# A change to a kernel

A Trainium2 kernel in raw Bass. Each change is traced through the code before it is run; then its result is given, and at the end why.

## The inputs

From the reference program:

~~~python
D_MODEL = 2048
BATCH = 1
SEQ = 256
DEPTH = 1
MIX_WIDTH = D_MODEL
POOL_WIDTH = MIX_WIDTH // 2
POOL_WINDOWS = (2, 4, 8, 16)
POOL_GROUP = POOL_WIDTH // len(POOL_WINDOWS)
FOX_WIDTH = MIX_WIDTH - POOL_WIDTH
FOX_HEADS = 8
FOX_HEAD_DIM = FOX_WIDTH // FOX_HEADS
Q_BLOCK = 128
IN_COLS = POOL_WIDTH + 3 * FOX_WIDTH + FOX_HEADS
N_MEM = 256
XATTN_HEADS = 4
XATTN_HEAD_DIM = D_MODEL // XATTN_HEADS
PEER_HEADS = 8
PEER_KEYS = 128
PEER_EXPERTS = PEER_KEYS * PEER_KEYS
PEER_QUERY_DIM = 256
PEER_HALF = PEER_QUERY_DIM // 2
PEER_TOPK = 16
PEER_TOKEN_CHUNK = 128
EPS = 1e-6
kernel_name = "hymba_pool_fox_peer_layer"
_drawn_inputs = setup_inputs
def setup_inputs(seed: int = 0) -> dict:
    key = jax.random.key(seed)
    ks = jax.random.split(key, 24)
    n = jax.random.normal
    D = D_MODEL
    f32 = jnp.float32
    return {
        "x": n(ks[0], (BATCH, SEQ, D), f32),
        "mem": n(ks[1], (BATCH, N_MEM, D), f32),
        "mix_norm": 1.0 + 0.05 * n(ks[2], (DEPTH, D), f32),
        "w_in": n(ks[3], (DEPTH, D, IN_COLS), f32) * D ** -0.5,
        "b_forget": 3.0 + 0.1 * n(ks[4], (DEPTH, FOX_HEADS), f32),
        "pool_w": n(ks[5], (DEPTH, len(POOL_WINDOWS), POOL_GROUP, POOL_GROUP), f32) * POOL_GROUP ** -0.5,
        "pool_scale": 1.0 + 0.1 * n(ks[6], (DEPTH, POOL_WIDTH), f32),
        "w_out": n(ks[7], (DEPTH, MIX_WIDTH, D), f32) * MIX_WIDTH ** -0.5,
        "xattn_norm": 1.0 + 0.05 * n(ks[8], (DEPTH, D), f32),
        "mem_norm": 1.0 + 0.05 * n(ks[9], (DEPTH, D), f32),
        "xattn_wq": n(ks[10], (DEPTH, D, D), f32) * D ** -0.5,
        "xattn_wk": n(ks[11], (DEPTH, D, D), f32) * D ** -0.5,
        "xattn_wv": n(ks[12], (DEPTH, D, D), f32) * D ** -0.5,
        "xattn_wo": n(ks[13], (DEPTH, D, D), f32) * D ** -0.5,
        "peer_norm": 1.0 + 0.05 * n(ks[14], (DEPTH, D), f32),
        "peer_wq": n(ks[15], (DEPTH, D, PEER_HEADS * PEER_QUERY_DIM), f32) * D ** -0.5,
        "peer_sub_keys": n(ks[16], (DEPTH, PEER_HEADS, 2, PEER_KEYS, PEER_HALF), f32) * PEER_HALF ** -0.5,
        "peer_u": n(ks[17], (DEPTH, PEER_EXPERTS, D), f32) * D ** -0.5,
        "peer_v": n(ks[18], (DEPTH, PEER_EXPERTS, D), f32) * 0.3,
        "final_norm": 1.0 + 0.05 * n(ks[19], (D,), f32),
    }
def setup_inputs(seed=0):
    import zlib
    import numpy as np
    out = dict(_drawn_inputs(seed))
    spreads = {}
    factors = {'b_forget': 24.424, 'xattn_norm': 5.683, 'mem_norm': 4.429, 'peer_norm': 6.705}
    for name, (base, spread) in spreads.items():
        noise = np.random.default_rng([zlib.crc32(name.encode()), seed]).standard_normal(out[name].shape)
        drawn = base * np.exp(spread * noise) if base else spread * noise
        out[name] = __import__('jax').numpy.asarray(drawn.astype(out[name].dtype))
    for name, factor in factors.items():
        out[name] = (out[name] * factor).astype(out[name].dtype)
    return out
~~~

## The kernel

This version passes the check below. Parts that the changes do not touch are left out, as marked.

~~~python
import concourse.bass as bass
from concourse import mybir
from contextlib import ExitStack
class Steps:
    def __init__(self, engine, semaphore, passed=None):
        self.engine, self.semaphore, self.passed, self.n = engine, semaphore, passed, 0
    def __call__(self, instruction, apart=False):
        instruction.then_inc(self.semaphore, 1)
        self.n, self.steps = self.n + 1, self.steps + 1
        self.engine.wait_ge(self.semaphore, self.n)
        if apart:
            self.engine.sem_inc(self.passed, 1)
# ... lines 13 to 23 left out
):
    F32, F32R, BF16, U32 = mybir.dt.float32, mybir.dt.float32r, mybir.dt.bfloat16, mybir.dt.uint32
    ALU, ACT, AX = mybir.AluOpType, mybir.ActivationFunctionType, mybir.AxisListType
    P = 128
    S, D = x.shape[1], x.shape[2]
    TT = S // P
    KT = D // P
    PW = pool_scale.shape[1]
# ... lines 32 to 38 left out
    PH = peer_sub_keys.shape[1]
    KEYS = peer_sub_keys.shape[3]
    TOP = 16
    EPS = 1e-6
    LOW, MASKED = -3.0e38, -1.0e30
    assert TT == 2 and FD == P and XT == 4 and KEYS == P and S == mem.shape[1]
    CW, KC = 512, 2
    CH = KT // KC
    RING = 4
    HALF = CH // 2
    CT = CW // P
    assert HALF == RING
    ITEMS = {}
    at = 0
    for name, cols in (("in", PW + 3 * (D - PW)), ("k", D), ("v", D), ("out", D), ("q", D), ("o", D), ("peer", D)):
        ITEMS[name] = (at, cols // CW)
        at += cols // CW
    LAST = at - 1
# ... lines 57 to 61 left out
    KB = 1024
    at_h, at_t1, at_t2 = base, base + 16 * KB, base + 48 * KB
    at_k, at_v, at_f = base + 80 * KB, base + 96 * KB, base + 120 * KB
    at_raw, at_split, at_small = base + 140 * KB, base + 156 * KB, base + 188 * KB
    small = [at_small]
    def put(name, shape, dt, offset=None):
        size = 4 if dt != BF16 else 2
        for n in shape[1:]:
            size *= n
        if offset is None:
            offset, small[0] = small[0], small[0] + (size + 31) // 32 * 32
        return nc.alloc_sbuf_tensor_at(name, shape, dt, offset=offset)
    h = put("h", [P, TT, D], F32, at_h)
# ... lines 75 to 80 stand in the diff
    inv = put("inv", [P, len(WINDOWS), S], F32, at_t2 + 8 * KB)
    diff = put("diff", [P, len(WINDOWS) * GT, S], F32, at_t2 + 12 * KB)
    sel = put("sel", [FH, FH, P], F32, at_t2 + 20 * KB)
    sel_r = put("sel_r", [FH, FH, P], F32R, at_t2 + 24 * KB)
    cum = put("cum", [FH, S], F32, at_t2 + 28 * KB)
    cum_hi = put("cum_hi", [FH, S], F32R, at_t2 + 29 * KB)
# ... lines 87 to 96 left out
    scores = put("scores", [P, TT, PH * 2 * KEYS], F32, at_v)
# ... lines 98 to 109 left out
    pq = put("pq", [P, 2, CT, S], F32, at_f)
# ... lines 111 to 123 left out
    G_MIX, G_MEM, G_X, G_PEER, G_POOL = 0, KT, 2 * KT, 3 * KT, 4 * KT
# ... lines 125 to 129 left out
    rstd = put("rstd", [P, TT], F32)
# ... lines 131 to 157 left out
    idx_u = put("idx_u", [P, 2, TOP], U32)
    idx_v = put("idx_v", [P, 2, TOP], U32)
# ... lines 160 to 165 left out
    w_q_r, w_o_r, w_peer_r = rows(xattn_wq), rows(xattn_wo), rows(peer_wq)
    u_rows, v_rows = peer_u.rearrange("o n d -> (o n) d"), peer_v.rearrange("o n d -> (o n) d")
    with ExitStack() as ctx:
        acc = ctx.enter_context(nc.psum_tensor("acc", [P, 2, 2, CW], F32))
        misc = ctx.enter_context(nc.psum_tensor("misc", [P, 4, CW], F32))
        def sem(name):
            return ctx.enter_context(nc.semaphore(name))
        mem_landed, small_landed, pool_landed = sem("mem_landed"), sem("small_landed"), sem("pool_landed")
        sk_landed, pgain_landed, fgain_landed, out_landed = sem("sk_landed"), sem("pgain_landed"), sem("fgain_landed"), sem("out_landed")
# ... lines 175 to 181 stand in the diff
        normed_ready = [sem(f"normed_ready{t}") for t in range(TT)]
        tr_ready, tr_hi, tr_lo = sem("tr_ready"), sem("tr_hi"), sem("tr_lo")
        f_done, fa_ready, fl_ready, cum_ready = sem("f_done"), sem("fa_ready"), sem("fl_ready"), sem("cum_ready")
        diff_ready, poolT_done = sem("diff_ready"), sem("poolT_done")
        qk_done, qk_read, fneg_ready, fexp_done, fp_ready = sem("qk_done"), sem("qk_read"), sem("fneg_ready"), sem("fexp_done"), sem("fp_ready")
        pT_done, pT_copied, fo_done, fo_hi, fo_lo = sem("pT_done"), sem("pT_copied"), sem("fo_done"), sem("fo_hi"), sem("fo_lo")
        h_copied = sem("h_copied")
# ... lines 189 to 195 stand in the diff
        dot_done, gelu_done, wts_ready, diag_ready, v_used = sem("dot_done"), sem("gelu_done"), sem("wts_ready"), sem("diag_ready"), sem("v_used")
        y_gained, y_rstd = sem("y_gained"), sem("y_rstd")
        y_done, y_added, y_squared, y_var, y_root, y_ready = sem("y_done"), sem("y_added"), sem("y_squared"), sem("y_var"), sem("y_root"), sem("y_ready")
        dve_step, act_step, pool_step, passed = sem("dve_step"), sem("act_step"), sem("pool_step"), sem("passed")
        x_squared, table_ready, zero_ready, v_added, y_scaled = sem("x_squared"), sem("table_ready"), sem("zero_ready"), sem("v_added"), sem("y_scaled")
# ... lines 201 to 204 left out
        HW = CW // 2
        WKC = KC * CW // HW
        FIRST = ITEMS["peer"][0]
        def head_chunk(slot, kt, col, width):
            at = kt * HW + col
            return slot[:, at // CW, at % CW:at % CW + width]
        def xo_bank(u):
            return acc[:, 1, u % 2, :] if u % 4 < 2 else misc[:, u % 4, :]
        PAIRS = KT // 2
# ... lines 214 to 223 stand in the diff
        def _(sp):
            def item(n, w, i, first=False, chunks=range(CH)):
                for j in chunks:
                    if not (first and j < RING):
                        sp.wait_ge((lo_even, lo_odd)[j % 2], n * HALF + (j // 2 - 1))
                    sp.dma_start(raw[:, j % RING, :, :],
                                 w[:, j * KC:(j + 1) * KC, bass.ts(i, CW)]).then_inc(raw_landed[j % RING], 16)
            for t in range(TT):
                sp.dma_start(h[:, t, :], x[0, t * P:(t + 1) * P, :]).then_inc(x_landed[t], 16)
            n0, _ = ITEMS["in"]
# ... lines 234 to 245 left out
            for name, w in (("k", w_k_r), ("v", w_v_r), ("out", w_out_r), ("q", w_q_r)):
                n0, items = ITEMS[name]
                with sp.Fori(0, items) as i:
                    item(i + n0, w, i)
            n0, items = ITEMS["o"]
            item(n0, w_o_r, 0, chunks=range(HALF))
            sp.wait_ge(xpT_done, XH)
            sp.dma_start(skraw[:, :, :], peer_sub_keys[0].rearrange("h c k d -> k (h c) d")).then_inc(sk_landed, 16)
            item(n0, w_o_r, 0, chunks=range(HALF, CH))
            sp.wait_ge(xo_done, 2 * XH)
            sp.dma_start(peer_gain[:, :], peer_norm[0:1, :].to_broadcast([P, D])).then_inc(pgain_landed, 16)
# ... lines 257 to 269 stand in the diff
                for half in range(2):
                    sp.wait_ge((y_scaled, y_ready)[half], c + 1)
                    cols = slice(half * D // 2, (half + 1) * D // 2)
                    sp.dma_start(out[0, c * P:(c + 1) * P, cols], y_out[:, c, cols]).then_inc(out_landed, 16)
            sp.wait_ge(out_landed, 16 * 2 * TT)
        @block.gpsimd
        def _(pool):
# ... lines 277 to 280 left out
            def low_parts(n, half, chunks=None):
                for j in chunks or range(half * HALF, half * HALF + HALF, 2):
                    pool.wait_ge(hi_done, n * CH + (j + 1))
                    nc.gpsimd.tensor_tensor(w_lo[:, j % RING, :, :], raw[:, j % RING, :, :],
                                            w_hi[:, j % RING, :, :].bitcast(F32), ALU.subtract).then_inc(lo_even, 1)
# ... lines 286 to 297 left out
                           allow_small_or_imprecise_dtypes=True).then_inc(consts, 1)
            step(nc.gpsimd.iota(inv[:, 0, :], pattern=[[1, S]], base=1, channel_multiplier=0,
                                allow_small_or_imprecise_dtypes=True))
# ... lines 301 to 309 stand in the diff
                nc.gpsimd.indirect_dma_start(
                    out=u_ring[:, k % 4, :], out_offset=None, in_=u_rows,
                    in_offset=bass.IndirectOffsetOnAxis(ap=idx_u[:, q, k:k + 1], axis=0)).then_inc(u_landed[k % 4], 16)
            def gather_v(g, q, k, fresh=False):
                if not (fresh and k < 4):
                    wait_apart(pool, v_used, g * TOP + (k - 3))
                nc.gpsimd.indirect_dma_start(
                    out=v_ring[:, k % 4, :], out_offset=None, in_=v_rows,
                    in_offset=bass.IndirectOffsetOnAxis(ap=idx_v[:, q, k:k + 1], axis=0)).then_inc(v_landed[k % 4], 16)
            def period(p, q):
                pool.wait_ge(routed, p + 1)
                pool.wait_ge(idx_v_ready, p)
# ... lines 322 to 345 stand in the diff
            pool.wait_ge(idx_v_ready, GROUPS)
            for k in range(TOP):
                if k - 4 in BY_DVE:
                    pool.wait_ge(v_added, BY_DVE.index(k - 4) + 1)
                elif k >= 4:
# ... lines 351 to 357 left out
        def _(act):
            def high_parts(n, half, first=False, chunks=None):
                for j in chunks or range(half * HALF, half * HALF + HALF):
                    act.wait_ge(raw_landed[j % RING], n * (2 * 16) + 16 * (j // RING + 1))
                    if not first:
                        act.wait_ge(chunk_used, n * CH + (j - RING + 1))
                    nc.scalar.activation(w_hi[:, j % RING, :, :], raw[:, j % RING, :, :], ACT.Copy).then_inc(hi_done, 1)
# ... lines 365 to 372 left out
            def pair_hi(pair, bank, hi, kt, gain):
                act.wait_ge(tr_ready, pair + 1)
                for kk in range(2):
                    ins = nc.scalar.activation(hi[:, bass.ds(kt + kk, 1), :], misc[:, bank, kk * S:(kk + 1) * S], ACT.Copy,
                                               scale=gains[:, bass.ds(kt + (gain + kk), 1)])
# ... lines 378 to 427 left out
            for p in range(PAIRS):
                act.wait_ge(tr_ready, PAIR0["mem"] + p + 1)
                for kk in range(2):
                    ins = nc.scalar.activation(t2_hi[:, 2 * p + kk, :], misc[:, p % 4, kk * S:(kk + 1) * S], ACT.Copy,
                                               scale=gains[:, G_MEM + 2 * p + kk:G_MEM + 2 * p + kk + 1])
                ins.then_inc(tr_hi, 1)
            n0, _ = ITEMS["k"]
# ... lines 435 to 437 left out
            for f in range(FH):
                if f == FH // 2:
                    high_parts(n0 + 1, 1)
                for t in range(TT):
                    part = foxs[:, f, t * P:(2 * t + 1) * P]
# ... lines 443 to 455 left out
            n0, items = ITEMS["v"]
# ... lines 457 to 459 left out
            def turn_hi(pair0, i, hi, gain):
                for p in range(2):
                    pair_hi(pair0 + 2 * i + p, 2 * (i % 2) + p, hi, 4 * i + 2 * p, gain)
            def residual_items(name, hi, gain, pair0, squares0):
                n0, items = ITEMS[name]
                for i in range(items):
# ... lines 466 to 472 stand in the diff
            def x_exps(i):
                q = i % 2
                for t in range(TT):
                    act.wait_ge(xneg_ready, i * TT + t + 1)
                    nc.scalar.activation(xp[:, i, t, :], misc[:, 2 * q + t, 0:S], ACT.Exp, bias=xneg[:, q, t:t + 1],
                                         scale=xfac[:, t:t + 1], accum_out=xsum[:, q, t:t + 1]).then_inc(xexp_done, 1)
            residual_items("out", t2_hi, G_X, PAIR0["h1"], 4)
            n0, items = ITEMS["q"]
            for i in range(items):
# ... lines 482 to 484 left out
                else:
                    turn_hi(PAIR0["h1"], ITEMS["out"][1] - 1, t2_hi, G_X)
                    root(3)
                high_parts(n0 + i + 1, 0)
            x_exps(XH - 1)
            for u in range(2 * XH):
# ... lines 491 to 503 stand in the diff
                                     accum_out=exp_sum[:, 0:1]).then_inc(gexp_done, 1)
            def diagonals(g, q, ks=range(TOP), fresh=False):
                act.wait_ge(wts_ready, g + 1)
                for k in ks:
                    if not fresh:
                        act.wait_ge(v_used, g * TOP + (k - 3))
                    nc.scalar.activation(diag[:, k % 4, :], ident[:, :], ACT.Copy, scale=wts[:, q, k:k + 1]).then_inc(diag_ready, 1)
            def gelu(g, q, c):
                act.wait_ge(dot_done, g * TOP + TOP)
                nc.scalar.activation(acts[:, q, :], dots[:, q, :], ACT.Gelu, scale=rstd[:, c:c + 1]).then_inc(gelu_done, 1)
            def period(p, q, c, second=False, last=False):
                if second:
                    diagonals(p - 1, 1 - q, range(4), fresh=True)
                if not last:
                    gate_exp(p + 1)
                diagonals(p - 1, 1 - q, range(4 if second else 0, TOP))
                gelu(p, q, c)
            def finish(c):
                for i in range(4):
# ... lines 523 to 525 left out
                    nc.scalar.activation(junk[:, i % 2, :], y_sum[:, c, i * CW:(i + 1) * CW], ACT.Square,
                                         accum_out=sq[:, c, i:i + 1]).then_inc(y_squared, 1)
                act.wait_ge(y_var, c + 1)
                nc.scalar.activation(rt[:, c:c + 1], ss[:, c:c + 1], ACT.Sqrt).then_inc(y_root, 1)
# ... lines 530 to 539 stand in the diff
                act.wait_ge(rstd_ready, 4)
                for t in range(TT):
# ... lines 542 to 555 stand in the diff
            period(1, 1, 0, second=True)
            for c in range(TT):
                with act.Fori(c * PH // 2 + 1 - c, (c + 1) * PH // 2 - c) as b:
                    period(b * 2, 0, c)
                    period(b * 2 + 1, 1, c)
# ... lines 561 to 570 left out
        def _(dve):
            step = Steps(dve, dve_step, passed=passed)
            def low_parts(n, half, chunks=None):
                for j in chunks or range(half * HALF + 1, half * HALF + HALF, 2):
                    dve.wait_ge(hi_done, n * CH + (j + 1))
                    nc.vector.tensor_tensor(w_lo[:, j % RING, :, :], raw[:, j % RING, :, :],
                                            w_hi[:, j % RING, :, :].bitcast(F32), ALU.subtract).then_inc(lo_odd, 1)
# ... lines 578 to 728 left out
            def fox_low(f):
                kt = PW // P + f
# ... lines 731 to 745 left out
            n0, items = ITEMS["v"]
# ... lines 747 to 753 left out
            def turn_lo(pair0, i, hi, lo, gain):
                for p in range(2):
                    pair_lo(tr_hi, pair0 + 4 + 2 * i + p + 1, 2 * (i % 2) + p, hi, lo, 4 * i + 2 * p, gain)
            def residual_items(name, hi, lo, gain, pair0):
# ... lines 758 to 774 stand in the diff
                        step(nc.vector.tensor_tensor(hn[:, :, i * CW:(i + 1) * CW], hs[:, i % 2, :, :],
                                                     peer_gain[:, i * CW:(i + 1) * CW].unsqueeze(1).to_broadcast([P, TT, CW]), ALU.mult))
            def x_max(i):
                q = i % 2
                for t in range(TT):
                    dve.wait_ge(xs_done, i * TT + t + 1)
                    step(nc.vector.tensor_reduce(xmax[:, q, t:t + 1], misc[:, 2 * q + t, 0:S], AX.X, ALU.max))
                    nc.vector.tensor_scalar(xneg[:, q, t:t + 1], xmax[:, q, t:t + 1], xfac[:, t:t + 1], -1.0,
                                            ALU.mult, ALU.mult).then_inc(xneg_ready, 1)
# ... lines 784 to 791 left out
            n0, items = ITEMS["q"]
# ... lines 793 to 818 left out
                x_turned(hd)
            for u in range(2 * XH - 4, 2 * XH):
# ... lines 821 to 837 stand in the diff
                    for row in rows[:-1]:
                        op(*row)
                    step(op(*rows[-1]), apart=apart)
                each(lambda values, left, maxima, places: nc.vector.max(maxima[:, 0:8], values), True)
                for values, left, maxima, places in rows:
                    nc.vector.max_index(places[:, 0:8], maxima[:, 0:8], values)
# ... lines 844 to 855 stand in the diff
                nc.vector.tensor_scalar(neg_best[:, :], best[:, 0:1], -1.0, None, ALU.mult).then_inc(nbest_ready, 1)
                nc.vector.tensor_scalar(ab[:, 0, :], pos[:, :], 4, None, ALU.logical_shift_right)
                step(nc.vector.tensor_scalar(ab[:, 1, :], pos[:, :], TOP - 1, None, ALU.bitwise_and))
                step(nc.vector.tensor_tensor(hot[:, :, :, :].rearrange("p a k i -> p (a k) i"),
                                             ab[:, :, :].rearrange("p a k -> p (a k)").unsqueeze(2).to_broadcast([P, 2 * TOP, TOP]),
                                             iota[:, :].unsqueeze(1).to_broadcast([P, 2 * TOP, TOP]), ALU.is_equal))
                step(nc.vector.tensor_tensor(hot[:, :, :, :], hot[:, :, :, :],
                                             top_at[:, :, :].unsqueeze(2).to_broadcast([P, 2, TOP, TOP]), ALU.mult))
                step(nc.vector.tensor_reduce(picked[:, :, :], hot[:, :, :, :], AX.X, ALU.add))
                nc.vector.scalar_tensor_tensor(idx_u[:, q, :], picked[:, 0, :], float(KEYS), picked[:, 1, :],
                                               ALU.mult, ALU.add).then_inc(routed, 1)
            def gates(g, q):
                dve.wait_ge(gexp_done, g + 1)
                step(nc.vector.reciprocal(exp_rec[:, :], exp_sum[:, :]))
                step(nc.vector.tensor_scalar(gate[:, q, :], exps[:, :], exp_rec[:, 0:1], None, ALU.mult))
            ROUTE_STEPS = 1 + 4 + 1 + 4 + 4 + 2
            def weights(g, q, fresh=False):
                dve.wait_ge(gelu_done, g + 1)
                if not fresh:
                    dve.wait_ge(diag_ready, g * TOP - (TOP - 1))
                nc.vector.tensor_tensor(wts[:, q, :], acts[:, q, :], gate[:, q, :], ALU.mult).then_inc(wts_ready, 1)
            def dot_products(g, q, c, ks, first=False):
                for k in ks:
                    dve.wait_ge(u_landed[k % 4], g * (16 * TOP // 4) + 16 * (k // 4 + 1))
                    if not (first and k == 0):
# ... lines 881 to 900 stand in the diff
                    dve.wait_ge(y_done, 1)
                else:
                    dve.wait_ge(v_landed[k % 4], GROUPS * (16 * TOP // 4))
                for i in range(4):
                    cols = slice(i * CW, (i + 1) * CW)
# ... lines 906 to 916 left out
                nc.vector.tensor_scalar(ss[:, c:c + 1], ss[:, c:c + 1], 1.0 / D, EPS, ALU.mult, ALU.add).then_inc(y_var, 1)
                dve.wait_ge(y_root, c + 1)
                nc.vector.reciprocal(rstd[:, c:c + 1], rt[:, c:c + 1]).then_inc(y_rstd, 1)
                dve.wait_ge(y_rstd, c + 1)
                nc.vector.scalar_tensor_tensor(y_out[:, c, D // 2:D], y_sum[:, c, D // 2:D], rstd[:, c:c + 1], final_gain[:, D // 2:D],
                                               ALU.mult, ALU.mult).then_inc(y_ready, 1)
            def two_periods(b, c, next_c, last=False):
                head = b * 2 - c * PH
# ... lines 925 to 960 stand in the diff
                two_periods(i + 1, 0, 0)
            step.leave(HB - 2)
            two_periods(HB - 1, 0, 1)
            with dve.Fori(0, HB - 1) as i:
# ... lines 965 to 982 left out
        def _(pe):
            def chunk_ready(n, j):
                pe.wait_ge((lo_even, lo_odd)[j % 2], n * HALF + (j // 2 + 1))
            def products(n, q, hi, lo, turned, between={}, ready=None):
# ... lines 987 to 1073 left out
            n0, items = ITEMS["k"]
            products(n0, 0, t2_hi, t2_lo, True, ready=(tr_lo, PAIRS + 4),
                     between={j: lambda j=j: [normed_pair(p, PAIRS + 1) for p in (4 + 2 * j, 5 + 2 * j)] for j in range(2)})
# ... lines 1077 to 1098 left out
            n0, items = ITEMS["v"]
            with pe.Fori(0, items // 2) as b:
                for q in range(2):
                    products(b * 2 + (n0 + q), q, t2_hi, t2_lo, False)
            pe.wait_ge(fo_lo, FH)
            def turn(name, pair0, i):
# ... lines 1105 to 1111 stand in the diff
                for p in range(4):
                    for a in range(4):
                        ins = nc.tensor.transpose(misc[:, p, a * P:(a + 1) * P], skraw[:, 4 * p + a, :], ident[:, :])
                    ins.then_inc(skT_done, 1)
            def residual_items(name, hi, lo, pair0, ready=None, first={}):
                n0, items = ITEMS[name]
                for i in range(items):
                    products(n0 + i, i % 2, hi, lo, False, ready=None if i else ready,
                             between={HALF - 1: lambda: turn(name, pair0, i - 1)} if i else first)
# ... lines 1121 to 1155 left out
            n0, items = ITEMS["q"]
            for i in range(items):
                products(n0 + i, i % 2, t2_hi, t2_lo, True, ready=None if i else (tr_lo, PAIR0["h1"] + 4),
                         between={HALF - 1: (lambda: x_scores(i - 1)) if i else (lambda: turn("out", PAIR0["h1"], ITEMS["out"][1] - 1))})
            x_turn(0)
            x_scores(XH - 1)
            x_turn(1)
            for hd in range(XH):
                x_values(hd)
# ... lines 1165 to 1211 stand in the diff
                banks = [misc[:, n, :] for n in range(4)] if c == 0 else [acc[:, n // 2, n % 2, :] for n in range(4)]
                for o in banks:
                    nc.tensor.matmul(o, zeros[:, 0:P], zeros[:, :], start=True, stop=False)
                with pe.Fori(c * PH, (c + 1) * PH - c) as g:
                    for k in range(TOP):
                        pe.wait_ge(v_landed[k % 4], g * (16 * TOP // 4) + 16 * (k // 4 + 1))
# ... lines 1218 to 1252 left out
~~~

## The check

Each version is built for the chip and then run in the instruction-level simulator with its race detector on. The run must end, and the outputs must be finite and agree with the reference within bounds. A version can fail by a data race, a semaphore race, a deadlock, NaN or inf, wrong values, a read of memory that it has not written, or a refusal by the build. The simulator fills memory that was never written with NaN and refuses most reads of bytes that still belong to an earlier tile.

## Change 1, to the kernel above

~~~diff
--- before.py
+++ after.py
@@ -75,6 +75,9 @@
     t1_hi, t1_lo = put("t1_hi", [P, KT, S], F32R, at_t1), put("t1_lo", [P, KT, S], F32R, at_t1 + 16 * KB)
     t2_hi, t2_lo = put("t2_hi", [P, KT, S], F32R, at_t2), put("t2_lo", [P, KT, S], F32R, at_t2 + 16 * KB)
     raw = put("raw", [P, RING, KC, CW], F32, at_raw)
+    SLOTS = 3 * RING
+    praw = put("praw", [P, SLOTS, KC, CW], F32, at_raw)
+    t2f = put("t2f", [P, KT, S], F32, at_t2)
     w_hi = put("w_hi", [P, RING, KC, CW], F32R, at_split)
     w_lo = put("w_lo", [P, RING, KC, CW], F32R, at_split + 16 * KB)
     poolw = put("poolw", [P, len(WINDOWS), GT, GT * P], F32, at_t2)
@@ -175,7 +178,8 @@
         x_landed = [sem(f"x_landed{t}") for t in range(TT)]
         raw_landed = [sem(f"raw_landed{s}") for s in range(RING)]
         hi_done, lo_even, lo_odd, chunk_used = sem("hi_done"), sem("lo_even"), sem("lo_odd"), sem("chunk_used")
-        acc_free, half_read = sem("acc_free"), sem("half_read")
+        acc_free, head_done, head_read = sem("acc_free"), sem("head_done"), sem("head_read")
+        peer_landed, peer_used = [sem(f"peer_landed{s}") for s in range(SLOTS)], sem("peer_used")
         consts, gains_T, gains_ready, wf_hi_done, wf_ready = sem("consts"), sem("gains_T"), sem("gains_ready"), sem("wf_hi_done"), sem("wf_ready")
         inv_ready = sem("inv_ready")
         squares, var_ready, root_ready, rstd_ready = sem("squares"), sem("var_ready"), sem("root_ready"), sem("rstd_ready")
@@ -189,7 +193,7 @@
         xs_done, xneg_ready, xexp_done, xp_ready = sem("xs_done"), sem("xneg_ready"), sem("xexp_done"), sem("xp_ready")
         xpT_done, xpT_copied, xo_done, xo_hi, xo_lo = sem("xpT_done"), sem("xpT_copied"), sem("xo_done"), sem("xo_hi"), sem("xo_lo")
         skT_done, skT_copied, ps_done = sem("skT_done"), sem("skT_copied"), sem("ps_done")
-        first_scores, scores_ready = sem("first_scores"), sem("scores_ready")
+        first_scores, second_scores, scores_ready = sem("first_scores"), sem("second_scores"), sem("scores_ready")
         u_landed = [sem(f"u_landed{s}") for s in range(4)]
         v_landed = [sem(f"v_landed{s}") for s in range(4)]
         routed, idx_v_ready, nbest_ready, gexp_done = sem("routed"), sem("idx_v_ready"), sem("nbest_ready"), sem("gexp_done")
@@ -214,10 +218,8 @@
         PAIR0 = {"x": 0, "mem": PAIRS, "h1": 2 * PAIRS, "h2": 3 * PAIRS}
         BY_DVE = [2, 5, 8, 11, 12, 13, 14, 15]
         BY_PE = [k for k in range(TOP) if k not in BY_DVE]
-        E0 = ITEMS["peer"][0]
-        EARLY = [(None, range(0, 4)), ((E0 + 1, 0, (2,)), ()), ((E0 + 1, 1, (HALF,)), range(4, 7)), ((E0 + 1, 1, (HALF + 2,)), ()),
-                 ((E0 + 2, 0, (0,)), range(7, 10)), ((E0 + 2, 0, (2,)), ()), ((E0 + 2, 1, (HALF,)), range(10, 11)),
-                 ((E0 + 2, 1, (HALF + 2,)), range(11, 13)), ((E0 + 3, 0), range(13, 16)), ((E0 + 3, 1), ())]
+        PC = CH * ITEMS["peer"][1]
+        AHEAD = 12
         def score_batch(b):
             return (b * HW, HW) if b < 2 else ((b - 1) * CW, CW)
         @block.sync
@@ -257,13 +259,20 @@
             with sp.Fori(1, items) as i:
                 item(i + n0, w_o_r, i)
             n0, items = ITEMS["peer"]
-            for j in range(CH):
-                sp.wait_ge((lo_even, lo_odd)[j % 2], n0 * HALF + (j // 2 - 1))
-                kt = j % HALF * WKC
-                sp.dma_start(raw[:, j % RING, :, :].rearrange("p k (a c) -> p (k a) c", c=HW),
-                             w_peer_r[:, kt:kt + WKC, j // HALF * HW:(j // HALF + 1) * HW]).then_inc(raw_landed[j % RING], 16)
-            with sp.Fori(1, items) as i:
-                item(i + n0, w_peer_r, i)
+            for c in range(PC):
+                i, j, u = c // CH, c % CH, c % SLOTS
+                if c < RING:
+                    sp.wait_ge((lo_even, lo_odd)[u % 2], n0 * HALF + (u // 2 - 1))
+                elif c < SLOTS:
+                    sp.wait_ge(chunk_used, n0 * CH - HALF + (u % RING + 1))
+                else:
+                    sp.wait_ge(peer_used, c - SLOTS + 1)
+                if i == 0:
+                    kt = j % HALF * WKC
+                    sp.dma_start(praw[:, u, :, :].rearrange("p k (a c) -> p (k a) c", c=HW),
+                                 w_peer_r[:, kt:kt + WKC, j // HALF * HW:(j // HALF + 1) * HW]).then_inc(peer_landed[u], 16)
+                else:
+                    sp.dma_start(praw[:, u, :, :], w_peer_r[:, j * KC:(j + 1) * KC, i * CW:(i + 1) * CW]).then_inc(peer_landed[u], 16)
             sp.wait_ge(scores_ready, items)
             sp.dma_start(final_gain[:, :], final_norm.rearrange("(o d) -> o d", o=1).to_broadcast([P, D])).then_inc(fgain_landed, 16)
             for c in range(TT):
@@ -301,9 +310,10 @@
             for g in range(len(WINDOWS) - 1, -1, -1):
                 step(nc.gpsimd.tensor_scalar(inv[:, g, :], inv[:, 0, :], float(WINDOWS[g]), None, ALU.min))
             pool.sem_inc(inv_ready, 1)
-            with pool.Fori(1, ITEMS["peer"][0]) as n:
+            with pool.Fori(1, ITEMS["peer"][0] - 1) as n:
                 low_parts(n, 1)
                 low_parts(n + 1, 0)
+            low_parts(ITEMS["peer"][0] - 1, 1)
             def gather_u(p, q, k, fresh=False):
                 if not (fresh and k < 4):
                     wait_apart(pool, dot_done, p * TOP + (k - 3))
@@ -322,24 +332,19 @@
                 for k in range(TOP):
                     gather_u(p, q, k)
                     gather_v(p - 1, 1 - q, k)
-            n0, _ = ITEMS["peer"]
-            low_parts(n0, 1)
-            low_parts(n0 + 1, 0, chunks=(0,))
             pool.wait_ge(routed, 1)
-            for part, ks in EARLY:
-                if part is not None:
-                    low_parts(*part)
-                for k in ks:
-                    gather_u(0, 0, k, fresh=True)
+            pool.wait_ge(chunk_used, ITEMS["peer"][0] * CH)
+            for k in range(TOP):
+                gather_u(0, 0, k, fresh=True)
             pool.wait_ge(routed, 2)
-            for k in range(4):
+            for k in range(AHEAD):
                 gather_u(1, 1, k)
             pool.wait_ge(idx_v_ready, 1)
-            pool.wait_ge(chunk_used, LAST * CH + CH)
+            pool.wait_ge(peer_used, PC)
             for k in range(TOP):
                 gather_v(0, 0, k, fresh=True)
-                if k + 4 < TOP:
-                    gather_u(1, 1, k + 4)
+                if k + AHEAD < TOP:
+                    gather_u(1, 1, k + AHEAD)
             with pool.Fori(1, GROUPS // 2) as b:
                 period(b * 2, 0)
                 period(b * 2 + 1, 1)
@@ -466,7 +471,8 @@
                     high_parts(n0 + i, 1)
                     if i:
                         turn_hi(pair0, i - 1, hi, gain)
-                    high_parts(n0 + i + 1, 0)
+                    if n0 + i + 1 < FIRST:
+                        high_parts(n0 + i + 1, 0)
                     act.wait_ge(acc_free, n0 + i + 3)
                     nc.scalar.activation(h[:, :, i * CW:(i + 1) * CW], hs[:, i % 2, :, :], ACT.Copy).then_inc(h_copied, 1)
                     square_sums(lambda t: hs[:, i % 2, t, :], i, i + squares0)
@@ -491,13 +497,10 @@
                 act.wait_ge(xo_done, u + 1)
                 nc.scalar.activation(t1_hi[:, 2 * u:2 * u + 2, :], xo_bank(u).rearrange("p (a s) -> p a s", a=2),
                                      ACT.Copy).then_inc(xo_hi, 1)
-            residual_items("o", t2_hi, G_PEER, PAIR0["h2"], 8)
+            residual_items("o", t2f, G_PEER, PAIR0["h2"], 8)
             n0, items = ITEMS["peer"]
-            turn_hi(PAIR0["h2"], ITEMS["o"][1] - 1, t2_hi, G_PEER)
-            high_parts(n0, 1, chunks=(HALF,))
+            turn_hi(PAIR0["h2"], ITEMS["o"][1] - 1, t2f, G_PEER)
             root(4)
-            high_parts(n0, 1, chunks=range(HALF + 1, CH))
-            high_parts(n0 + 1, 0)
             def gate_exp(g):
                 act.wait_ge(nbest_ready, g + 1)
                 nc.scalar.activation(exps[:, :], best[:, :], ACT.Exp, bias=neg_best[:, 0:1],
@@ -530,10 +533,13 @@
                 act.wait_ge(y_rstd, c + 1)
                 nc.scalar.activation(y_out[:, c, 0:D // 2], y_out[:, c, 0:D // 2], ACT.Copy, scale=rstd[:, c:c + 1]).then_inc(y_scaled, 1)
             def evacuate_queries(i):
-                act.wait_ge(chunk_used, (n0 + i) * CH + CH)
+                act.wait_ge(peer_used, i * CH + CH)
                 if i >= 2:
                     act.wait_ge(ps_done, TT * i)
-                nc.scalar.activation(pq[:, i % 2, :, :], acc[:, i % 2, :, :].rearrange("p b (c s) -> p (b c) s", s=S),
+                if i == 0:
+                    nc.scalar.activation(pq[:, 0, CT // 2:, :], acc[:, 1, 0, :].rearrange("p (c s) -> p c s", s=S), ACT.Copy).then_inc(acc_free, 1)
+                    return
+                nc.scalar.activation(pq[:, i % 2, :, :], acc[:, (i + 1) % 2, :, :].rearrange("p b (c s) -> p (b c) s", s=S),
                                      ACT.Copy).then_inc(acc_free, 1)
             def peer_scores(b):
                 at, width = score_batch(b)
@@ -542,14 +548,20 @@
                     act.wait_ge(ps_done, b * TT + t + 1)
                     ins = nc.scalar.activation(scores[:, t, at:at + width], misc[:, 2 * (b % 2) + t, 0:width], ACT.Copy, scale=rstd[:, t:t + 1])
                 ins.then_inc(scores_ready, 1)
+            act.wait_ge(peer_used, HALF)
+            nc.scalar.activation(pq[:, 0, 0:2, P:S], acc[:, 0, 1, 0:2 * P].rearrange("p (c s) -> p c s", s=P), ACT.Copy).then_inc(head_read, 1)
+            act.wait_ge(rstd_ready, 4)
+            act.wait_ge(ps_done, 2)
+            at, width = score_batch(0)
+            nc.scalar.activation(scores[:, 1, at:at + width], misc[:, 1, 0:width], ACT.Copy, scale=rstd[:, 1:2]).then_inc(second_scores, 1)
             gate_exp(0)
-            for i in range(1, items):
-                high_parts(n0 + i, 1)
-                peer_scores(i)
-                if i < items - 1:
-                    high_parts(n0 + i + 1, 0)
-                    evacuate_queries(i)
+            evacuate_queries(0)
+            peer_scores(1)
+            evacuate_queries(1)
+            peer_scores(2)
             gate_exp(1)
+            evacuate_queries(2)
+            peer_scores(3)
             gelu(0, 0, 0)
             evacuate_queries(items - 1)
             peer_scores(items)
@@ -758,17 +770,19 @@
                 n0, items = ITEMS[name]
                 for i in range(items):
                     low_parts(n0 + i, 1)
-                    if i:
+                    if i and name != "o":
                         turn_lo(pair0, i - 1, hi, lo, gain)
-                    elif name == "o":
+                    elif not i and name == "o":
                         for p in range(4):
                             dve.wait_ge(skT_done, p + 1)
                             nc.vector.tensor_copy(skT[:, 4 * p:4 * p + 4, :], misc[:, p, :].rearrange("p (a s) -> p a s", a=4)).then_inc(skT_copied, 1)
-                    low_parts(n0 + i + 1, 0, chunks=(1,))
+                    if n0 + i + 1 < FIRST:
+                        low_parts(n0 + i + 1, 0, chunks=(1,))
                     dve.wait_ge(chunk_used, (n0 + i) * CH + CH)
                     nc.vector.tensor_tensor(hs[:, i % 2, :, :], acc[:, i % 2, :, :], h[:, :, i * CW:(i + 1) * CW],
                                             ALU.add).then_inc(acc_free, 1)
-                    low_parts(n0 + i + 1, 0, chunks=(3,))
+                    if n0 + i + 1 < FIRST:
+                        low_parts(n0 + i + 1, 0, chunks=(3,))
                     if name == "o":
                         dve.wait_ge(pgain_landed, 16)
                         dve.wait_ge(acc_free, n0 + i + 3)
@@ -821,17 +835,12 @@
                 xo_low(u)
             residual_items("o", t2_hi, t2_lo, G_PEER, PAIR0["h2"])
             n0, items = ITEMS["peer"]
-            turn_lo(PAIR0["h2"], ITEMS["o"][1] - 1, t2_hi, t2_lo, G_PEER)
             reciprocal_root(4, 3 * 4 * TT)
-            low_parts(n0, 1, chunks=(HALF + 1,))
-            dve.wait_ge(chunk_used, n0 * CH + HALF)
-            nc.vector.tensor_copy(pq[:, 0, 0:2, :], acc[:, 0, 0, :].rearrange("p (c s) -> p c s", s=S)).then_inc(half_read, 1)
-            low_parts(n0, 1, chunks=(HALF + 3,))
+            dve.wait_ge(head_done, 1)
+            nc.vector.tensor_copy(pq[:, 0, 0:2, 0:P], acc[:, 0, 0, 0:2 * P].rearrange("p (c s) -> p c s", s=P)).then_inc(head_read, 1)
             at, width = score_batch(0)
-            for t in range(TT):
-                dve.wait_ge(ps_done, t + 1)
-                ins = nc.vector.tensor_scalar(scores[:, t, at:at + width], misc[:, t, 0:width], rstd[:, t:t + 1], None, ALU.mult)
-            ins.then_inc(first_scores, 1)
+            dve.wait_ge(ps_done, 1)
+            nc.vector.tensor_scalar(scores[:, 0, at:at + width], misc[:, 0, 0:width], rstd[:, 0:1], None, ALU.mult).then_inc(first_scores, 1)
             dve.wait_ge(first_scores, 1)
             def top16(rows):
                 def each(op, apart):
@@ -844,12 +853,10 @@
                 each(lambda values, left, maxima, places: nc.vector.match_replace(left, maxima[:, 0:8], values, LOW), True)
                 each(lambda values, left, maxima, places: nc.vector.max(maxima[:, 8:16], left), True)
                 each(lambda values, left, maxima, places: nc.vector.max_index(places[:, 8:16], maxima[:, 8:16], left), True)
-            def route(g, q, c, head, amid=None):
+            def route(g, q, c, head):
                 step(nc.vector.tensor_copy(cur[:, :, :], scores[:, c, bass.ds(head * (2 * KEYS), 2 * KEYS)].rearrange("p (a k) -> p a k", a=2)),
                      apart=True)
                 top16([(cur[:, a, :], rest[:, a, :], top[:, a, :], top_at[:, a, :]) for a in range(2)])
-                if amid is not None:
-                    amid()
                 step(nc.vector.tensor_tensor(cand[:, :, :], top[:, 0, :].unsqueeze(2).to_broadcast([P, TOP, TOP]),
                                              top[:, 1, :].unsqueeze(1).to_broadcast([P, TOP, TOP]), ALU.add), apart=True)
                 top16([(cand[:, :, :].rearrange("p a b -> p (a b)"), cand_rest[:, :, :].rearrange("p a b -> p (a b)"), best, pos)])
@@ -881,20 +888,17 @@
                         dve.wait_ge(dot_done, g * TOP + k)
                     nc.vector.tensor_tensor_reduce(out=product[:, :], in0=u_ring[:, k % 4, :], in1=hn[:, c, :], scale=1.0, scalar=0.0,
                                                    op0=ALU.mult, op1=ALU.add, accum_out=dots[:, q, k:k + 1]).then_inc(dot_done, 1)
-            def period(g, q, c, next_c, next_head, second=False, last=False):
-                if not second:
-                    for s in range(4):
-                        dve.wait_ge(v_landed[s], g * (16 * TOP // 4) - 16 * TOP // 4)
+            def period(g, q, c, next_c, next_head, last=False):
+                for s in range(4):
+                    dve.wait_ge(v_landed[s], g * (16 * TOP // 4) - 16 * TOP // 4)
                 dve.wait_ge(routed, g + 1)
                 nc.vector.tensor_copy(idx_v[:, q, :], idx_u[:, q, :]).then_inc(idx_v_ready, 1)
-                weights(g - 1, 1 - q, fresh=second)
+                weights(g - 1, 1 - q)
                 dve.wait_ge(wts_ready, g)
-                if second:
-                    dot_products(g, q, c, range(0, 4))
                 if not last:
                     route(g + 1, 1 - q, next_c, next_head)
                     gates(g + 1, 1 - q)
-                dot_products(g, q, c, range(4 if second else 0, TOP))
+                dot_products(g, q, c, range(0, TOP))
             def finish(c):
                 k = TOP - 1
                 if c == 0:
@@ -925,36 +929,26 @@
                 period(b * 2, 0, c, c, head + 1)
                 period(b * 2 + 1, 1, c, next_c, (head + 2) if next_c == c else 0, last=last)
             route(0, 0, 0, 0)
-            low_parts(n0 + 1, 0, chunks=(1,))
             dve.wait_ge(routed, 1)
             nc.vector.tensor_copy(idx_v[:, 0, :], idx_u[:, 0, :]).then_inc(idx_v_ready, 1)
-            dve.wait_ge(chunk_used, n0 * CH + CH)
-            nc.vector.tensor_copy(pq[:, 0, 2:4, :], acc[:, 0, 1, :].rearrange("p (c s) -> p c s", s=S)).then_inc(acc_free, 1)
-            low_parts(n0 + 1, 0, chunks=(3,))
+            dot_products(0, 0, 0, range(0, 4), first=True)
             gates(0, 0)
-            low_parts(n0 + 1, 1, chunks=(HALF + 1,))
-            dot_products(0, 0, 0, range(0, 3), first=True)
-            low_parts(n0 + 1, 1, chunks=(HALF + 3,))
-            dot_products(0, 0, 0, range(3, 4))
-            low_parts(n0 + 2, 0, chunks=(1,))
-            dot_products(0, 0, 0, range(4, 6))
+            dot_products(0, 0, 0, range(4, 8))
             dve.wait_ge(scores_ready, 1)
-            route(1, 1, 0, 1, amid=lambda: low_parts(n0 + 2, 0, chunks=(3,)))
-            low_parts(n0 + 2, 1, chunks=(HALF + 1,))
-            dot_products(0, 0, 0, range(6, 7))
-            low_parts(n0 + 2, 1, chunks=(HALF + 3,))
-            dot_products(0, 0, 0, range(7, 9))
-            low_parts(n0 + 3, 0, chunks=(1,))
-            dot_products(0, 0, 0, range(9, 10))
-            low_parts(n0 + 3, 0, chunks=(3,))
-            dot_products(0, 0, 0, range(10, 12))
-            low_parts(n0 + 3, 1, chunks=(HALF + 1,))
-            dot_products(0, 0, 0, range(12, 13))
-            low_parts(n0 + 3, 1, chunks=(HALF + 3,))
-            dot_products(0, 0, 0, range(13, 16))
+            route(1, 1, 0, 1)
+            dve.wait_ge(routed, 2)
+            nc.vector.tensor_copy(idx_v[:, 1, :], idx_u[:, 1, :]).then_inc(idx_v_ready, 1)
+            dot_products(0, 0, 0, range(8, TOP))
             gates(1, 1)
+            dot_products(1, 1, 0, range(0, 8))
+            weights(0, 0, fresh=True)
+            dve.wait_ge(wts_ready, 1)
+            dot_products(1, 1, 0, range(8, AHEAD))
+            dve.wait_ge(scores_ready, 2)
+            route(2, 0, 0, 2)
+            gates(2, 0)
+            dot_products(1, 1, 0, range(AHEAD, TOP))
             dve.wait_ge(scores_ready, items)
-            period(1, 1, 0, 0, 2, second=True)
             HB = PH // 2
             with dve.Fori(0, HB - 2) as i:
                 step.enter(i, 2 * ROUTE_STEPS)
@@ -1105,7 +1099,7 @@
                 pe.wait_ge(acc_free, ITEMS[name][0] + i + 3)
                 for p in range(2):
                     transposes(None, 2 * (i % 2) + p, lambda t, kk: hs[:, i % 2, t, (2 * p + kk) * P:(2 * p + kk + 1) * P],
-                               tr_lo, pair0 + 4 + 2 * i + p - 3)
+                               tr_hi if name == "o" else tr_lo, pair0 + 4 + 2 * i + p - 3)
             def sub_keys():
                 pe.wait_ge(sk_landed, 16)
                 pe.wait_ge(xo_lo, 2 * XH)
@@ -1165,47 +1159,76 @@
                 if hd + 2 < XH:
                     x_turn(hd + 2)
             residual_items("o", t1_hi, t1_lo, PAIR0["h2"], ready=(xo_lo, 0), first={HALF - 1: sub_keys})
-            def p_scores(b):
-                if b == 0:
-                    pe.wait_ge(half_read, 1)
-                    i, cs = 0, range(0, 2)
-                else:
+            def p_scores(b, ts=range(TT)):
+                if b:
                     i, cs = b - 1, (range(CT) if b > 1 else range(2, CT))
                     pe.wait_ge(acc_free, ITEMS["peer"][0] + i + 3)
+                else:
+                    i, cs = 0, range(0, 2)
                 if b == 2:
                     pe.wait_ge(first_scores, 1)
+                    pe.wait_ge(second_scores, 1)
                 elif b > 2:
                     pe.wait_ge(scores_ready, b - 2)
-                for t in range(TT):
+                for t in ts:
+                    if b == 0:
+                        pe.wait_ge(head_read, t + 1)
                     for c in cs:
                         at = (c - cs[0]) * KEYS
                         ins = nc.tensor.matmul(misc[:, 2 * (b % 2) + t, at:at + KEYS], pq[:, i % 2, c, t * P:(t + 1) * P],
                                                skT[:, i * CT + c, :], start=True, stop=True)
                     ins.then_inc(ps_done, 1)
+            def head_chunks(bank, half, j, cols):
+                u, width = half * HALF + j, cols.stop - cols.start
+                for kk in range(WKC):
+                    kt = j * WKC + kk
+                    for ct in range(2):
+                        ins = nc.tensor.matmul(bank[:, ct * width:(ct + 1) * width], head_chunk(praw[:, u], kk, ct * P, P),
+                                               t2f[:, kt, cols], start=kt == 0 and ct == 0,
+                                               stop=kt == KT - 1 and ct == 1, skip_group_check=True)
+                return ins
             n0, items = ITEMS["peer"]
             pe.wait_ge(acc_free, n0 + 1)
-            for j in range(CH):
-                head, s = j // HALF, j % RING
-                if head == 0:
-                    pe.wait_ge(tr_lo, PAIR0["h2"] + 4 + (j + 1) * WKC // 2)
-                chunk_ready(n0, j)
-                for kk in range(WKC):
-                    kt = j % HALF * WKC + kk
-                    for ct in range(2):
-                        o = acc[:, 0, head, ct * S:(ct + 1) * S]
-                        wh, wl = (head_chunk(w[:, s], kk, ct * P, P) for w in (w_hi, w_lo))
-                        nc.tensor.matmul(o, wh, t2_hi[:, kt, :], start=kt == 0 and ct == 0, stop=False, skip_group_check=True)
-                        nc.tensor.matmul(o, wh, t2_lo[:, kt, :], start=False, stop=False, skip_group_check=True)
-                        ins = nc.tensor.matmul(o, wl, t2_hi[:, kt, :], start=False, stop=kt == KT - 1 and ct == 1, skip_group_check=True)
-                    if j == HALF and kk == 1:
-                        pe.wait_ge(skT_copied, 4)
-                        p_scores(0)
-                ins.then_inc(chunk_used, 1)
+            for j in range(HALF):
+                pe.wait_ge(tr_hi, PAIR0["h2"] + 4 + (j + 1) * WKC // 2)
+                pe.wait_ge(peer_landed[j], 16)
+                ins = head_chunks(acc[:, 0, 0], 0, j, slice(0, P))
                 if j == 0:
                     turn("o", PAIR0["h2"], ITEMS["o"][1] - 1)
-            products(n0 + 1, 1, t2_hi, t2_lo, True, between={0: lambda: p_scores(1)})
-            products(n0 + 2, 0, t2_hi, t2_lo, True, between={HALF - 1: lambda: p_scores(2)})
-            products(n0 + 3, 1, t2_hi, t2_lo, True, between={HALF - 1: lambda: p_scores(3)})
+            ins.then_inc(head_done, 1)
+            for j in range(HALF):
+                ins = head_chunks(acc[:, 0, 1], 0, j, slice(P, S))
+                ins.then_inc(peer_used, 1)
+                if j == 0:
+                    pe.wait_ge(skT_copied, 4)
+                    p_scores(0, ts=(0,))
+            for j in range(HALF):
+                pe.wait_ge(peer_landed[HALF + j], 16)
+                ins = head_chunks(acc[:, 1, 0], 1, j, slice(0, S))
+                ins.then_inc(peer_used, 1)
+                if j == 0:
+                    p_scores(0, ts=(1,))
+            def query_item(i, between):
+                q = (i + 1) % 2
+                if i == 1:
+                    pe.wait_ge(head_read, 2)
+                else:
+                    pe.wait_ge(acc_free, n0 + i + 1)
+                for j in range(CH):
+                    c = i * CH + j
+                    pe.wait_ge(peer_landed[c % SLOTS], 16 * (c // SLOTS + 1))
+                    for kk in range(KC):
+                        kt = j * KC + kk
+                        for ct in range(CT):
+                            ins = nc.tensor.matmul(acc[:, q, ct // 2, ct % 2 * S:(ct % 2 + 1) * S], praw[:, c % SLOTS, kk, ct * P:(ct + 1) * P],
+                                                   t2f[:, kt, :], start=kt == 0 and ct % 2 == 0, stop=kt == KT - 1 and ct % 2 == 1,
+                                                   skip_group_check=True)
+                    ins.then_inc(peer_used, 1)
+                    if j == between:
+                        p_scores(i)
+            query_item(1, 0)
+            query_item(2, HALF - 1)
+            query_item(3, HALF - 1)
             p_scores(4)
             pe.wait_ge(scores_ready, items)
             for c in range(TT):
~~~

### Trace

1. Hunks, with CH=8, HALF=4, WKC=4, HW=256, peer n0=28, PC=32, SLOTS=12.
- New `praw` (12 slots at `at_raw`) and `t2f` (F32 at `at_t2`).
- New semaphores `head_done`, `head_read`, `peer_landed[12]`, `peer_used`, `second_scores`; `half_read` removed.
- `EARLY` removed; `PC`, `AHEAD=12` added.
- SP loads the peer weights into `praw`.
- Pool stops low parts at item 27; gather order and waits change.
- ACT skips high parts for peer, writes `t2f`, and has a new evacuation order.
- DVE drops `turn_lo` for "o" and the peer low parts; copies a quarter of `pq[:,0]`; prologue reordered.
- PE: `turn("o")` waits on `tr_hi`; fp32 matmuls from `praw` and `t2f`; `acc` bank parity flips.

2. Space and aliasing. One slot is 2×512×4 = 4 KiB, so `praw` spans 140 to 188 KiB and ends at `at_small`. Slots 0-3 are `raw`, 4-7 `w_hi`, 8-11 `w_lo`. `t2f` is 16 KiB over `t2_hi`. All 16 kt of `t2f` are written under that name by `turn_hi` for i=0..3, and every `praw` slot by a DMA. The semaphore count grows by 15; the Trainium skill's overview page gives 256 per core.

3. Can SP overwrite a live slot?
- c=0 waits `lo_even` 111. Item 27's even chunks 0,2,4,6 give 109..112, so 111 is chunk 4, which sat in raw slot 0. c=2 waits 112, chunk 6. Odd slots mirror this on `lo_odd`. Each low part waited on `hi_done`, so ACT's read of raw is covered too.
- c=4 waits `chunk_used` 221 = 27×8+5, chunk 4 consumed, `w_hi` slot 0. c=8 waits 221 for `w_lo` slot 0; c=11 waits 224.
- c=12 waits `peer_used` 1, raised by the second head loop's j=0, the later of the two readers of slot 0. c=31 (slot 7) waits 20, the count after chunk 19, which used slot 7.
- PE waits `16 * (c // SLOTS + 1)`: 32 for c=12, 48 for c=31. Each slot holds one DMA in flight.

4. Are the low and high counts still reached? Pool's `Fori(1, 27)` ends with (26,1),(27,0), then `low_parts(27, 1)` brings `lo_even` to 112. ACT and DVE skip only the peer items, 28 to 31. `chunk_used` ends at 224, the value Pool waits for; `peer_used` ends at 4+4+24 = 32 = PC.

5. `tr_hi` in place of `tr_lo`. `turn_lo` waits `tr_hi` at `pair0 + 4 + 2 * i + p + 1`, so `tr_hi` carries the same +4 offset. Turn i=2, p=0 waits pair0+5, ACT's read of pair 0 in bank 0, now the bank's only reader. For i=0 the last readers of `misc` are DVE's `skT` copies, issued before the add that raises `acc_free` to 27, which `turn` waits for. Head loop j=0 waits pair0+6 (kt 0..3); j=3 waits pair0+12, fed by `turn("o", …, 3)` issued at j=0.

6. `acc` banks. Item n evacuated gives `acc_free` n+3.
- `acc[:,0,0]` and `acc[:,0,1]`: wait 29, item 26 evacuated.
- `acc[:,1,0]`: needs item 27; `turn("o", 3)` already waited 30.
- `query_item(1)` writes `acc[:,0]` after `head_read` 2, both head readers done.
- `query_item(2)` writes `acc[:,1]` after 31, `evacuate_queries(0)`; item 3 writes `acc[:,0]` after 32.
- Readers: DVE reads bank (0,0) while PE writes (0,1); ACT reads (0,1) while PE writes (1,0). No bank is shared.
- `start` is set once per bank, and the ct regions have disjoint columns. The Trainium skill's "PSUM — Partial Sum Buffer" page names this idiom as working: the second group finds its bits clear and overwrites.

7. Can `head_read >= 1` be met by the wrong engine? DVE and ACT both increment it. ACT's increment follows `peer_used` 4, raised by the j=3 matmul, which PE issues after the wait at j=0 has passed. Only DVE's copy can meet value 1. Likewise ACT's first `acc_free` increment (31) follows `peer_used` 8, after PE saw 30. `head_done` rides on the last matmul; the Trainium skill's "TensorE: Matmul & The Clock Gate" page states matmuls finish in program order.

8. `misc` and `pq`.
- Batch 0 writes banks 0,1 after `tr_hi` pair0+12; batch 1 writes banks 2,3 after `acc_free` 31.
- Batch 2 reuses 0,1 after `first_scores` and `second_scores`; batch 3 after `scores_ready` 1; batch 4 after 2.
- `pq[:,0,0:2,0:P]` comes from DVE, `P:S` from ACT, `2:4` from evacuation 0; shapes are [2,128], [2,128], [2,256].
- Evacuation 2 rewrites `pq[:,0]` after `ps_done` 4; evacuation 3 rewrites `pq[:,1]` after 6.
- Earlier tenants at `at_f` are in lines left out.

9. Is there a cycle in the prologue?
- `gates(0,0)` needs `gate_exp(0)`, behind `ps_done` 2, which needs only ACT's own head copy.
- `p_scores(3)` needs `acc_free` 33, behind `gate_exp(1)`, behind `route(1)`, which needs `scores_ready` 1 and dots 0..7. Gathers for group 0 depend only on `dot_done`.
- Evacuation 3 follows `gelu(0)` (`dot_done` 16), reached without PE.
- `gather_u(1,1,11)` waits `dot_done` 24, given by `dot_products(1,1,0,range(0,8))`. Dots 8..11 then reach 28.
- `gates(2,0)` needs `gate_exp(2)` in ACT's `period(1, …, second=True)`, behind `wts_ready` 1, raised earlier.
- `gather_u(1,1,12)` follows `peer_used` 32 and waits 25; k=15 waits 28. Every wait has a producer ahead of it.

10. Routing buffers. `route(1)` rewrites `best` after `gates(0)` waited `gexp_done` 1; `route(2)` after `gexp_done` 2. `gate[:,0]` is rewritten after `wts_ready` 1. `idx_u[:,0]` is rewritten after all group-0 `u_landed` waits. `idx_v[:,1]` is copied after `routed` 2, so `idx_v_ready` is 2 when Pool's `period(2)` needs it. Head 1 reads columns 256..511 (batch 1), head 2 reads 512..767 (batch 2, `scores_ready` 2). `route` and `gates` still run three times before the `Fori`.

11. Operands. The new matmuls take F32 SBUF on both sides, moving width 128 or 256, output inside one bank in fp32. ACT reads PSUM and writes SBUF. `head_chunk(praw[:, u], kk, …)` maps kk×256+col into the [2,512] slot as the DMA's `(k a) c` view laid it. Full fp32 replaces the three-term split and is no less exact.

12. Weighing. No traced access lacks an order, and no wait lacks a producer. The riskiest new access is the SP DMA into slots 4-11 over `w_hi` and `w_lo`, closed by `sp.wait_ge(chunk_used, n0 * CH - HALF + (u % RING + 1))`. Next is the shared `head_read`, closed by `act.wait_ge(peer_used, HALF)`. The placement of the rings and of `pq`'s neighbours is left out. The forecast is that the version passes.

Verdict before the run: it passes the check (chance of passing: 80 in 100).

### Result

The version passed the check. It also gave the right result on a Trainium2 chip.

## Why change 1 passed

A near version failed with a data race:

~~~text
PsumBankConflict: PSUM bank conflict (core 0): DVE READ(acc) and the earlier PE WRITE(acc) both use PSUM bank 0, partitions 0-31, and nothing orders them: the earlier instruction is PE instruction #4449 and engine DVE is only synchronized with PE instructions through #4441.
Prior Instruction I-9427 :  PE Matmult out=[dt.float32@acc_set+384:[[2048, 128], [1, 128]]] in=[dt.float32@t2f_56_set+896:[[4096, 128], [1, 128]], dt.float32@praw_55_set+896:[[12288, 128], [1, 128]]] start_tensor_calc=False stop_tensor_calc=False tile_size=(128, 128) tile_position=(0, 0)  update:S[peer_used]++1
[cut]
~~~

From that version to this one:

~~~diff
--- before.py
+++ after.py
@@ -537,6 +537,8 @@
                 if i >= 2:
                     act.wait_ge(ps_done, TT * i)
-                cs = slice(0, CT) if i else slice(CT // 2, CT)
-                nc.scalar.activation(pq[:, i % 2, cs, :], acc[:, i % 2, :, :].rearrange("p b (c s) -> p (b c) s", s=S)[:, cs, :],
+                if i == 0:
+                    nc.scalar.activation(pq[:, 0, CT // 2:, :], acc[:, 1, 0, :].rearrange("p (c s) -> p c s", s=S), ACT.Copy).then_inc(acc_free, 1)
+                    return
+                nc.scalar.activation(pq[:, i % 2, :, :], acc[:, (i + 1) % 2, :, :].rearrange("p b (c s) -> p (b c) s", s=S),
                                      ACT.Copy).then_inc(acc_free, 1)
             def peer_scores(b):
@@ -548,5 +550,5 @@
                 ins.then_inc(scores_ready, 1)
             act.wait_ge(peer_used, HALF)
-            nc.scalar.activation(pq[:, 0, 0:2, P:S], acc[:, 0, 0, :].rearrange("p (c s) -> p c s", s=S)[:, :, P:S], ACT.Copy).then_inc(head_read, 1)
+            nc.scalar.activation(pq[:, 0, 0:2, P:S], acc[:, 0, 1, 0:2 * P].rearrange("p (c s) -> p c s", s=P), ACT.Copy).then_inc(head_read, 1)
             act.wait_ge(rstd_ready, 4)
             act.wait_ge(ps_done, 2)
@@ -836,5 +838,5 @@
             reciprocal_root(4, 3 * 4 * TT)
             dve.wait_ge(head_done, 1)
-            nc.vector.tensor_copy(pq[:, 0, 0:2, 0:P], acc[:, 0, 0, :].rearrange("p (c s) -> p c s", s=S)[:, :, 0:P]).then_inc(head_read, 1)
+            nc.vector.tensor_copy(pq[:, 0, 0:2, 0:P], acc[:, 0, 0, 0:2 * P].rearrange("p (c s) -> p c s", s=P)).then_inc(head_read, 1)
             at, width = score_batch(0)
             dve.wait_ge(ps_done, 1)
@@ -1177,12 +1179,12 @@
                                                skT[:, i * CT + c, :], start=True, stop=True)
                     ins.then_inc(ps_done, 1)
-            def head_chunks(half, j, cols, first, last):
-                u = half * HALF + j
+            def head_chunks(bank, half, j, cols):
+                u, width = half * HALF + j, cols.stop - cols.start
                 for kk in range(WKC):
                     kt = j * WKC + kk
                     for ct in range(2):
-                        ins = nc.tensor.matmul(acc[:, 0, half, ct * S + cols.start:ct * S + cols.stop], head_chunk(praw[:, u], kk, ct * P, P),
-                                               t2f[:, kt, cols], start=first and kt == 0 and ct == 0,
-                                               stop=last and kt == KT - 1 and ct == 1, skip_group_check=True)
+                        ins = nc.tensor.matmul(bank[:, ct * width:(ct + 1) * width], head_chunk(praw[:, u], kk, ct * P, P),
+                                               t2f[:, kt, cols], start=kt == 0 and ct == 0,
+                                               stop=kt == KT - 1 and ct == 1, skip_group_check=True)
                 return ins
             n0, items = ITEMS["peer"]
@@ -1191,10 +1193,10 @@
                 pe.wait_ge(tr_hi, PAIR0["h2"] + 4 + (j + 1) * WKC // 2)
                 pe.wait_ge(peer_landed[j], 16)
-                ins = head_chunks(0, j, slice(0, P), True, False)
+                ins = head_chunks(acc[:, 0, 0], 0, j, slice(0, P))
                 if j == 0:
                     turn("o", PAIR0["h2"], ITEMS["o"][1] - 1)
             ins.then_inc(head_done, 1)
             for j in range(HALF):
-                ins = head_chunks(0, j, slice(P, S), False, True)
+                ins = head_chunks(acc[:, 0, 1], 0, j, slice(P, S))
                 ins.then_inc(peer_used, 1)
                 if j == 0:
@@ -1203,11 +1205,14 @@
             for j in range(HALF):
                 pe.wait_ge(peer_landed[HALF + j], 16)
-                ins = head_chunks(1, j, slice(0, S), True, True)
+                ins = head_chunks(acc[:, 1, 0], 1, j, slice(0, S))
                 ins.then_inc(peer_used, 1)
                 if j == 0:
                     p_scores(0, ts=(1,))
             def query_item(i, between):
-                q = i % 2
-                pe.wait_ge(acc_free, n0 + i + 1)
+                q = (i + 1) % 2
+                if i == 1:
+                    pe.wait_ge(head_read, 2)
+                else:
+                    pe.wait_ge(acc_free, n0 + i + 1)
                 for j in range(CH):
                     c = i * CH + j
~~~

The tightest place is the first peer head, which PE now computes in two token halves so that DVE can copy the first half early. DVE's copy waits only on `dve.wait_ge(head_done, 1)`, raised by the last matmul of the first loop, while PE goes straight on to the second loop.

The deciding rule is from the Trainium skill's "PSUM — Partial Sum Buffer" page: two engines on one bank and quadrant collide even on disjoint columns, so the guard goes by bank, not address. The message applies the same rule.

In the near version both halves went to `acc[:, 0, half, ct * S + cols.start:ct * S + cols.stop]` with half 0, which is bank 0. The named write, `acc_set+384`, is 1×256+128: ct=1, columns `P:S`, a second-loop matmul carrying `S[peer_used]++1`. The DVE reader's line is cut, but the counts name it: #4441 is eight matmuls (`WKC` × 2) before #4449, the last of the first loop, which raises `head_done`, so the reader is the `pq[:, 0, 0:2, 0:P]` copy.

Here `head_chunks(acc[:, 0, 1], 0, j, slice(P, S))` moves the second half to bank 1, and `head_chunks(acc[:, 1, 0], 1, j, slice(0, S))` moves head 1 to bank 2. PE returns to banks 0 and 1 only after `pe.wait_ge(head_read, 2)`, when both copies are done. The chip run gave the right result.

The trace in hindsight. The forecast was right. Step 6 decided it: DVE reads bank (0,0) while PE writes (0,1), ACT reads (0,1) while PE writes (1,0), and `head_read` 2 guards the reuse. Step 9 is false in three details, though no cycle follows: `ps_done` 2 waits on `head_read` 2, so it needs DVE's copy as well as ACT's; the group-0 gathers also wait on `routed` 1 and `chunk_used` 224; and `dot_done` 16 is not reached without PE, since it follows `scores_ready` 1, which needs PE's `p_scores(1)`. Step 12 ranked the `praw` loads as riskiest; the near version broke at the bank split of step 6 instead.

Steps 5 and 6 inferred the +4 offset of `tr_hi` and `acc_free` = n+3 from printed waits, as the early increments are left out. Steps 8 and 12 left open the tenants of `at_f` and the ring placement; step 11 did not test the builder on F32 matmuls. The pass settles these for the check.

To carry over. When a matmul result is split so that one part is evacuated while PE still writes the other, check that the parts sit in different PSUM banks (or quadrants); disjoint columns are not enough. Then follow every later user whose bank has shifted.
